# A change to a kernel

A Trainium2 kernel in raw Bass. Each change is traced through the code before it is run; then its result is given, and at the end why.

## The inputs

From the reference program:

~~~python
D_MODEL = 1024
BATCH = 1
SEQ = 512
DEPTH = 2
GRID_W = 64
CTX_LEN = 256
N_MIXERS = 2
N_MLA_LAYERS = (DEPTH + 1) // 2
N_CONV_LAYERS = DEPTH // 2
MLA_HEADS = 8
QK_NOPE = 128
QK_ROPE = 64
QK_DIM = QK_NOPE + QK_ROPE
V_DIM = 128
Q_LORA = 384
KV_LORA = 256
ROPE_FREQS = QK_ROPE // 4
ROPE_THETA = 10000.0
ATTN_SCALE = QK_DIM ** -0.5
Q_BLOCK = 128
CONV_WIDTH = 3
N_EXPERTS = 16
EC_CAPACITY = 2
D_EXPERT = 1024
EPS = 1e-6
ADA_INIT = 0.5
kernel_name = "hybrid_mla_shortconv_ecmoe_dit"
_drawn_inputs = setup_inputs
def setup_inputs(seed: int = 0) -> dict:
    key = jax.random.key(seed)
    ks = jax.random.split(key, 24)
    def nrm(k, shape, scale):
        return jax.random.normal(k, shape, jnp.float32) * scale
    return {
        "x": nrm(ks[0], (BATCH, SEQ, D_MODEL), 1.0),
        "c": nrm(ks[1], (BATCH, D_MODEL), 1.0),
        "ctx": nrm(ks[2], (BATCH, CTX_LEN, D_MODEL), 1.0),
        "c_ctx": nrm(ks[3], (D_MODEL,), 1.0),
        "norm_mix": 1.0 + nrm(ks[4], (DEPTH, D_MODEL), 0.1),
        "norm_ffn": 1.0 + nrm(ks[5], (DEPTH, D_MODEL), 0.1),
        "ada_w": nrm(ks[6], (DEPTH, D_MODEL, 6 * D_MODEL), ADA_INIT * D_MODEL ** -0.5),
        "ada_b": nrm(ks[7], (DEPTH, 6 * D_MODEL), 0.01),
        "mla_w_in": nrm(ks[8], (N_MLA_LAYERS, D_MODEL, Q_LORA + KV_LORA + QK_ROPE), D_MODEL ** -0.5),
        "mla_q_norm": 1.0 + nrm(ks[9], (N_MLA_LAYERS, Q_LORA), 0.1),
        "mla_w_qb": nrm(ks[10], (N_MLA_LAYERS, Q_LORA, MLA_HEADS * QK_DIM), Q_LORA ** -0.5),
        "mla_kv_norm": 1.0 + nrm(ks[11], (N_MLA_LAYERS, KV_LORA), 0.1),
        "mla_w_kvb": nrm(ks[12], (N_MLA_LAYERS, KV_LORA, MLA_HEADS * (QK_NOPE + V_DIM)), KV_LORA ** -0.5),
        "mla_q_gain": 1.0 + nrm(ks[13], (N_MLA_LAYERS, QK_DIM), 0.1),
        "mla_k_gain": 1.0 + nrm(ks[14], (N_MLA_LAYERS, QK_DIM), 0.1),
        "mla_w_out": nrm(ks[15], (N_MLA_LAYERS, MLA_HEADS * V_DIM, D_MODEL), (MLA_HEADS * V_DIM) ** -0.5),
        "conv_w_in": nrm(ks[16], (N_CONV_LAYERS, D_MODEL, 3 * D_MODEL), D_MODEL ** -0.5),
        "conv_w": nrm(ks[17], (N_CONV_LAYERS, CONV_WIDTH, D_MODEL), CONV_WIDTH ** -0.5),
        "conv_w_out": nrm(ks[18], (N_CONV_LAYERS, D_MODEL, D_MODEL), D_MODEL ** -0.5),
        "router_w": nrm(ks[19], (DEPTH, D_MODEL, N_EXPERTS), D_MODEL ** -0.5),
        "exp_w_gate": nrm(ks[20], (DEPTH, N_EXPERTS, D_MODEL, D_EXPERT), D_MODEL ** -0.5),
        "exp_w_up": nrm(ks[21], (DEPTH, N_EXPERTS, D_MODEL, D_EXPERT), D_MODEL ** -0.5),
        "exp_w_down": nrm(ks[22], (DEPTH, N_EXPERTS, D_EXPERT, D_MODEL), D_EXPERT ** -0.5),
    }
def setup_inputs(seed=0):
    import zlib
    import numpy as np
    out = dict(_drawn_inputs(seed))
    spreads = {}
    factors = {'ctx': 4.267,
     'ada_b': 3.113,
     'mla_q_norm': 8.0,
     'mla_kv_norm': 5.673,
     'mla_q_gain': 8.0,
     'mla_k_gain': 8.0,
     'norm_ffn': 4.217}
    for name, (base, spread) in spreads.items():
        noise = np.random.default_rng([zlib.crc32(name.encode()), seed]).standard_normal(out[name].shape)
        drawn = base * np.exp(spread * noise) if base else spread * noise
        out[name] = __import__('jax').numpy.asarray(drawn.astype(out[name].dtype))
    for name, factor in factors.items():
        out[name] = (out[name] * factor).astype(out[name].dtype)
    return out
~~~

## The kernel

This version passes the check below. Parts that the changes do not touch are left out, as marked.

~~~python
from contextlib import ExitStack
import numpy as np
import concourse.bass as bass
from concourse import mybir
F32 = mybir.dt.float32
U32 = mybir.dt.uint32
ALU = mybir.AluOpType
ACT = mybir.ActivationFunctionType
AX = mybir.AxisListType
P = 128
BANK = 512
GRID_W = 64
ROPE_THETA = 10000.0
EPS = 1e-6
EC_CAPACITY = 2
class Chain:
    def __init__(self, eng, sem):
        self.eng, self.sem, self.n = eng, sem, 0
    def link(self, ins):
        self.n = self.n + 1
        ins.then_inc(self.sem, 1)
        self.eng.wait_ge(self.sem, self.n)
# ... lines 23 to 25 left out
def first_then_loop(eng, body, n, last=0):
# ... lines 27 to 31 left out
def build(nc, x, c, ctx, c_ctx, norm_mix, norm_ffn, ada_w, ada_b, mla_w_in, mla_q_norm, mla_w_qb,
          mla_kv_norm, mla_w_kvb, mla_q_gain, mla_k_gain, mla_w_out, conv_w_in, conv_w, conv_w_out,
          router_w, exp_w_gate, exp_w_up, exp_w_down, ident_in, rope_in, tok_in, out):
    _, T, D = x.shape
    CX = ctx.shape[1]
    KEYS = CX + T
    KC = D // P
    XT, CT = T // P, CX // P
# ... lines 40 to 46 left out
    HEADS = mla_w_qb.shape[2] // QK
    PAIRS = HEADS // 2
    LAT = mla_w_in.shape[2]
    VD = mla_w_kvb.shape[2] // HEADS - NOPE
    E, FF = exp_w_gate.shape[1], exp_w_gate.shape[3]
    CAP = EC_CAPACITY * T // E
    SCALE = float(QK) ** -0.5
    HALF = D // 2
    SCR = KEYS // 2
    GROUP = 4 * BANK
    FIRST_LOADS = 4
    GROUPS = [(L, s) for L in range(2) for s in range(6 * D // GROUP)]
    UNITS = (len(GROUPS) - 1) * KC // 2
    assert VD == P and D == FF == 2 * BANK and T == BANK and CAP * 2 == P and D == KC * P and LAT == QL + KVL + ROPE
    es = ExitStack()
    with es:
        def sb(name, cols, dt=F32, rows=P):
            return es.enter_context(nc.sbuf_tensor(name, [rows, cols], dt))[:, :]
        def sem(name):
            return es.enter_context(nc.semaphore(name))
        R = [sb(f"ring{n}", KC * FF) for n in range(3)]
        W = sb("work", 22528)
        PS = es.enter_context(nc.psum_tensor("ps", [P, 8, BANK], F32))
        def view(t, lo, *dims):
            n = int(np.prod(dims))
            v = t[:, lo:lo + n]
            if len(dims) == 2:
                v = v.rearrange("p (a b) -> p a b", b=dims[1])
            if len(dims) == 3:
                v = v.rearrange("p (a b c) -> p a b c", b=dims[1], c=dims[2])
            return v
        ident = sb("ident", P)
# ... lines 79 to 83 left out
        cond_T = view(sb("cond_T", KC * 32), 0, KC, 32)
        eps = sb("eps", 1)
        ada_part = view(sb("ada_part", 2 * BANK), 0, 2, BANK)
        junk = ada_part.rearrange("p a b -> p (a b)")
        modv = [[view(sb(f"mod{L}{n}", 2 * KC * 2), 0, 2, KC, 2) for n in "mf"] for L in range(2)]
        scl = [[view(sb(f"scl{L}{n}", KC * 2), 0, KC, 2) for n in "mf"] for L in range(2)]
        gate_mix = [sb(f"gate_mix{L}", D) for L in range(2)]
        gate_ffn = [sb(f"gate_ffn{L}", HALF) for L in range(2)]
        router = [view(sb(f"router{L}", KC * E), 0, KC, E) for L in range(2)]
        rope_cs = view(sb("rope_cs", 2 * XT * 2 * 2 * RF), 0, 2, XT * 2, 2 * RF)
        rope_gain = view(W, 22272, 2, ROPE)
        gqk = sb("gqk", 1)
        stat = sb("stat", 96)
        smal = sb("smal", 64)
# ... lines 98 to 112 stand in the diff
        w_kvb = view(W, 4608, KVC, HEADS * (NOPE + VD))
        qlT = view(W, 8704, QC, T)
        kvlT = view(W, 10240, KVC, KEYS)
        krot = view(W, 11776, NT, ROPE)
        rows_in = view(W, 12288, NT, D)
# ... lines 118 to 122 left out
        qT = view(W, 16896, 2, T)
        qTr = view(W, 17920, T)
# ... lines 125 to 141 left out
        SLOT = 4 * FF
        SLOT_AT = [(W, 0), (W, SLOT), (W, 2 * SLOT), (R[1], SLOT), (R[0], 0), (R[0], SLOT), (R[1], 0), (R[2], 0), (R[2], SLOT)]
        SLOTS = len(SLOT_AT)
        slot_rows = [view(t, lo, 4, FF) for t, lo in SLOT_AT]
        slot_cols = [view(t, lo, KC, HALF) for t, lo in SLOT_AT]
        CONV_SLOT = {(1, 0): 6, (2, 0): 7, (0, 0): 8, (1, 1): 0, (2, 1): 1, (0, 1): 2}
        OUT_SLOT, HT1_SLOT = (4, 5), 3
# ... lines 149 to 151 left out
        def loads_of(L, n):
# ... lines 153 to 155 left out
            sl = slot_of(L, n)
            return before + sum(slot_of(0, m) == sl for m in range(CHUNKS)) + (sl != HT1_SLOT)
        def conv_loads(sl):
            return 1 + sum(slot_of(0, m) == sl for m in range(CHUNKS))
        hT1 = slot_cols[HT1_SLOT]
        xnc = view(W, 16384, XT, D)
        zT = view(W, 16384, KC, T)
        c_sb = view(W, 20480, 2, T)
        u_pad = view(W, 21504, T + 2)
        y_sb = ada_part[:, 0, :]
# ... lines 166 to 174 stand in the diff
        silu_a = view(W, 18944, BANK)
        hid = view(W, 19456, BANK)
        hidT = view(W, 19968, BANK)
        y_s = view(W, 20480, BANK)
        pick = view(W, 20992, T)
        tok_ids = ada_part[:, 0, :]
        cond_in, vec_in, misc_in = sem("cond_in"), sem("vec_in"), sem("misc_in")
        rows_in_s = [sem("ctx_in"), sem("x_in")]
        win_in, whead_in = sem("win_in"), sem("whead_in")
        mixw_in = [sem("mla_out_in")]
        xres_in = sem("xres_in")
        slot_in = [sem(f"slot_in{n}") for n in range(SLOTS)]
        silu_c, consts, setup_T, setup_out = (sem(n) for n in ("silu_c", "consts", "setup_T", "setup_out"))
        std_in, xn_in, inT, inT_a, inT_d = (sem(n) for n in ("std_in", "xn_in", "inT", "inT_a", "inT_d"))
        ada_in = [sem(f"ada_in{u}") for u in range(4)]
        unit_mm, unit_added, out_half_in = (sem(n) for n in ("unit_mm", "unit_added", "out_half_in"))
        unit_in = [sem("unit_in0"), sem("unit_in1")]
        ada_main, ada_rows, ada_sum, ada_out, mod_ready = (sem(n) for n in (
            "ada_main", "ada_rows", "ada_sum", "ada_out", "mod_ready"))
        lat_done, lat_a, lat_d, lat_std, lat_n, latT, latT_d, krot_ready = (sem(n) for n in (
            "lat_done", "lat_a", "lat_d", "lat_std", "lat_n", "latT", "latT_d", "krot_ready"))
        proj, proj_a, proj_d, sq_ready, ss_ready, std_ready, rk_ready, kn_ready, krs_ready = (sem(n) for n in (
            "proj", "proj_a", "proj_d", "sq_ready", "ss_ready", "std_ready", "rk_ready", "kn_ready", "krs_ready"))
        qg_ready, qrot_d, qrot_p, trn, trn_a, trn_d = (sem(n) for n in (
# ... lines 199 to 212 stand in the diff
         y_ok, pick_ok, spread, added) = layer_sems(
            "used", "tok_ok", "row_copied", "xs_in0_", "xs_in1_", "xs_T", "xs_mod",
            "silu_ok", "hid_ok", "hid_T", "hidT_ok", "y_ok", "pick_ok", "spread", "added")
        TILES = [CT + t for t in range(XT)] + list(range(CT))
        UP = UNITS // PAIRS
# ... lines 218 to 221 left out
        K_PARTS = [(0, 8), (8, 2 * NT)]
# ... lines 223 to 229 left out
        def quarter(rows, q):
            lo = (q // 4) * HALF + q % 4
            return rows[:, lo:lo + HALF - 3:4]
# ... lines 233 to 236 left out
        def _(sp):
            sp.dma_start(rows_in[:, 0:CT, :], ctx[0].rearrange("(t p) d -> p t d", p=P)).then_inc(rows_in_s[0], 16)
            sp.dma_start(rows_in[:, CT:NT, :], x[0].rearrange("(t p) d -> p t d", p=P)).then_inc(rows_in_s[1], 16)
            for u in range(FIRST_LOADS):
                if u == FIRST_LOADS - 1:
                    sp.wait_ge(vec_in, 16 * 11)
                sp.dma_start(first_ada[u], ada_w[0, 2 * u * P:(2 * u + 2) * P, 0:GROUP].rearrange("(k p) n -> p k n", p=P)
                             ).then_inc(ada_in[u], 16)
            sp.dma_start(w_in, mla_w_in[0].rearrange("(k p) n -> p k n", p=P)).then_inc(win_in, 16)
            for L in range(2):
                sp.dma_start(gate_mix[L], ada_b[L:L + 1, 2 * D:3 * D].to_broadcast([P, D])).then_inc(misc_in, 16)
# ... lines 248 to 253 left out
            for h in range(2):
                sp.dma_start(rope_gain[:, h, :], (mla_q_gain, mla_k_gain)[h][:, NOPE:QK].to_broadcast([P, ROPE])).then_inc(misc_in, 16)
# ... lines 256 to 258 left out
            sp.wait_ge(ada_main, FIRST_LOADS)
            sp.dma_start(w_kvb, mla_w_kvb[0].rearrange("(k p) n -> p k n", p=P)).then_inc(whead_in, 16)
            sp.dma_start(w_qb, mla_w_qb[0].rearrange("(k p) n -> p k n", p=P)).then_inc(whead_in, 16)
            sp.wait_ge(lat_done, NT)
            for n in range(UNITS):
                if n >= 2:
                    sp.wait_ge(unit_mm, n - 1)
# ... lines 266 to 269 left out
            def load_chunk(L, n):
                w, half = (exp_w_gate, exp_w_up, exp_w_down)[n % 6 // 2], n % 2
                sp.dma_start(slot_rows[slot_of(L, n)], w[L, n // 6][half * HALF:(half + 1) * HALF, :].rearrange("(p m) n -> p m n", m=4)
                             ).then_inc(slot_in[slot_of(L, n)], 16)
            def load_ring(L, n0):
                for n in range(n0, CHUNKS):
                    if n >= SLOTS:
                        sp.wait_ge(used[L], n - SLOTS + 1)
                    load_chunk(L, n)
            sp.wait_ge(proj, 10 * PAIRS)
            load_chunk(0, 0)
            load_chunk(0, 1)
            for h, done in ((0, mixw_in[0]), (1, out_half_in)):
                sp.wait_ge(unit_mm, UNITS - 1 + h)
                sp.dma_start(mla_out[h], mla_w_out[0, :, h * BANK:(h + 1) * BANK].rearrange("(k p) n -> p k n", p=P)
                             ).then_inc(done, 16)
            sp.wait_ge(krs_ready, PAIRS)
            load_chunk(0, 2)
            sp.wait_ge(trn, 8 * PAIRS)
            load_chunk(0, 3)
# ... lines 290 to 296 stand in the diff
                sp.dma_start(slot_cols[sl], conv_w_in[0, :, m * D + h * HALF:m * D + (h + 1) * HALF].rearrange("(k p) n -> p k n", p=P)
                             ).then_inc(slot_in[sl], 16)
            for n, (m, h) in enumerate(CONV_SLOT):
                sp.wait_ge(used[0], CHUNKS - SLOTS + n + 1)
                load_conv(m, h)
            for h in range(2):
                sp.wait_ge(used[0], CHUNKS - 1 + h)
                sp.dma_start(slot_cols[OUT_SLOT[h]], conv_w_out[0, :, h * HALF:(h + 1) * HALF].rearrange("(k p) n -> p k n", p=P)
                             ).then_inc(slot_in[OUT_SLOT[h]], 16)
            sp.wait_ge(conv_mm, KC // 2)
            for n in range(3):
                load_chunk(1, n)
# ... lines 309 to 316 stand in the diff
                sp.dma_start(out_rows[t * P:(t + 1) * P, :], acc[:, t, :]).then_inc(out_stored, 16)
            sp.wait_ge(out_stored, 16 * XT)
        @block.tensor
        def _(pe):
            mm, tr = nc.tensor.matmul, nc.tensor.transpose
            def ada_slices(bank, src, k0, first, last_k):
                for kk in range(2):
                    for g in range(4):
                        last = mm(PS[32 * g:32 * g + 32, bank, :], cond_T[:, k0 + kk, :], src[:, kk, g * BANK:(g + 1) * BANK],
                                  start=first and kk == 0, stop=last_k and kk == 1)
# ... lines 327 to 330 left out
            def ada_collect(c):
                L, part = GROUPS[c]
                sums = ada_part[:, c % 2, :]
                for q in range(4):
                    cols = sums[:, q * P:(q + 1) * P] if part == 0 else quarter(sums, q)
# ... lines 336 to 347 left out
            tr(PS[:, 7, 0:2 * KC], cond_rows[0:2 * KC, :], ident[0:2 * KC, 0:2 * KC]).then_inc(setup_T, 1)
# ... lines 349 to 407 left out
            def pair(i):
# ... lines 409 to 481 left out
                def probs_T(t):
                    for n, (b, parts) in enumerate(PT_PARTS):
                        pe.wait_ge(p_norm, 8 * i + 2 * t + 1 + max(j for j, q in parts))
                        if n == 1:
                            wait(pe, pT_d, 4 * i + t)
                        else:
                            wait(pe, pT_a, 8 * i + 2 * t + n // 2 - 1)
# ... lines 489 to 491 left out
                def values(m):
                    if m == 0:
                        pe.wait_ge(unit_added, UP * i + UP)
                    else:
                        pe.wait_ge(oT_ready, 2 * i + 1)
                    pe.wait_ge(pT_a, 8 * i + 4 * m + 4)
                    pe.wait_ge(pT_d, 4 * i + 2 * m + 2)
                    for j in range(2):
                        for q in range(NT):
                            last = mm(PS[:, 7, j * 2 * P:(j + 1) * 2 * P], kvtok[:, q, 256 * j + NOPE:256 * j + NOPE + VD],
# ... lines 502 to 512 left out
            for i in range(PAIRS):
                pair(i)
            def mixer_out(L):
                if L == 0:
# ... lines 517 to 564 stand in the diff
            def experts(L):
                def rows_T(e):
                    pe.wait_ge((xs_in0, xs_in1)[e % 2][L], 16 * (e // 2) + 16)
                    if e >= 1:
# ... lines 569 to 571 left out
                    for q in range(4):
                        last = tr(PS[:, 2, q * P:(q + 1) * P], quarter(xs[:, e % 2, :], q), ident)
                    last.then_inc(xs_T[L], 1)
                def halves(bank, lhsT, n0):
                    for j in range(2):
                        sl = slot_of(L, n0 + j)
                        pe.wait_ge(slot_in[sl], 16 * loads_of(L, n0 + j))
# ... lines 579 to 635 left out
            for n in range(KC):
                if n >= 2:
                    pe.wait_ge(z_ready, n - 1)
                for m in (1, 2, 0):
                    sl = CONV_SLOT[m, n // 4]
# ... lines 641 to 651 left out
        def _(act):
# ... lines 653 to 681 left out
            for g in range(KC):
                act.wait_ge(inT, g + 1)
                f(hT[:, g, CX:KEYS], PS[:, T_BANKS[g % 5], :], ACT.Identity, bias=modv[0][0][:, 0, g, 0:1],
                  scale=scl[0][0][:, g, 0:1]).then_inc(inT_a, 1)
# ... lines 686 to 703 left out
            def pair(i):
# ... lines 705 to 717 left out
                def square_k(m):
                    act.wait_ge(proj_a, 5 * i + 4 + m)
                    act.wait_ge(proj_d, 5 * i + 4 + m)
                    lo, hi = K_PARTS[m]
                    f(sqk[:, lo:hi, :], kvtok.rearrange("p t (h n) -> p (t h) n", h=2)[:, lo:hi, 0:NOPE],
                      ACT.Square).then_inc(sq_ready, 1)
                def root_k(m):
                    act.wait_ge(ss_ready, 3 * i + 2 + m)
                    lo, hi = K_PARTS[m]
                    f(smal[:, 16 + lo:16 + hi], smal[:, lo:hi], ACT.Sqrt, bias=eps, scale=1.0 / QK).then_inc(std_ready, 1)
# ... lines 728 to 743 left out
                def take_pT(t, j):
                    act.wait_ge(pT_done, 12 * i + 3 * t + 2 * j + 1)
                    f(pT[j][:, 0:4, t * P:(t + 1) * P], PS[:, 4 + 2 * j, :].rearrange("p (a b) -> p a b", a=4),
                      ACT.Copy).then_inc(pT_a, 1)
                def take_o(m):
                    act.wait_ge(pv_done, 2 * i + m + 1)
                    f(oT[:, 2 * i:2 * i + 2, m * 2 * P:(m + 1) * 2 * P], PS[:, 7, :].rearrange("p (a b) -> p a b", a=2),
                      ACT.Copy).then_inc(oT_ready, 1)
                for t in range(XT):
                    for j in range(2):
# ... lines 754 to 756 left out
                        f(prob[:, j, :].rearrange("p (a b) -> p a b", a=2), PS[:, 2 * j:2 * j + 2, 0:SCR], ACT.Exp,
                          bias=stat[:, 64 + j:65 + j], scale=SCALE, accum_out=stat[:, 68 + j:69 + j]).then_inc(exp_done, 1)
                        if t >= 1:
                            take_pT(t - 1, j)
                take_o(0)
                take_pT(XT - 1, 0)
                take_pT(XT - 1, 1)
                take_o(1)
# ... lines 765 to 781 stand in the diff
                    if e >= 1:
                        act.wait_ge(hid_ok[L], e)
                    f(silu_a, PS[:, 0, :], ACT.Silu).then_inc(silu_ok[L], 1)
                    act.wait_ge(hid_T[L], e + 1)
                    if e >= 1:
                        act.wait_ge(used[L], 6 * e)
                    f(hidT, PS[:, 3, :], ACT.Copy).then_inc(hidT_ok[L], 1)
            act.wait_ge(pv_done, HEADS)
            act.dma_start(acc, x[0].rearrange("(t p) d -> p t d", p=P)).then_inc(xres_in, 16)
            router_part(0)
            experts(0)
            f(stat[:, 95:96], eps, ACT.Sqrt)
            for t in range(XT):
                act.wait_ge(added[0], XT * (E - 1) + t + 1)
                own.link(f(junk, acc[:, t, :], ACT.Square, accum_out=stat[:, t:t + 1]))
                f(stat[:, 8 + t:9 + t], stat[:, t:t + 1], ACT.Sqrt, bias=eps, scale=1.0 / D).then_inc(x_final, 1)
            for g in range(KC):
                act.wait_ge(inT, 12 + g + 1)
                f(hT1[:, g, :], PS[:, g % 4, :], ACT.Identity, bias=modv[1][0][:, 0, g, 0:1],
                  scale=scl[1][0][:, g, 0:1]).then_inc(inT_a, 1)
            for n in range(KC):
# ... lines 803 to 805 left out
                f(c_sb[:, n % 2, :], PS[:, 3 * (n % 2) + 1, :], ACT.Copy).then_inc(c_copied, 1)
# ... lines 807 to 810 left out
        def _(dve):
# ... lines 812 to 814 left out
            v.memset(eps, EPS).then_inc(consts, 1)
# ... lines 816 to 820 left out
            for j in range(NT):
                v.tensor_scalar(rows_in[:, j, :], rows_in[:, j, :], stat[:, 8 + j:9 + j], None, ALU.mult).then_inc(xn_in, 1)
# ... lines 823 to 830 left out
            def ada_take(c):
# ... lines 832 to 834 left out
                for g in range(4):
# ... lines 836 to 841 left out
                    elif m == 0:
                        row = gate_mix[L][:, half * BANK:(half + 1) * BANK]
# ... lines 844 to 862 left out
            for n, j in enumerate(TILES):
                row = lat[:, n % 2, :]
# ... lines 865 to 899 left out
            def pair(i):
# ... lines 901 to 904 left out
                def add_unit(q):
# ... lines 906 to 912 left out
                    else:
                        dve.wait_ge(unit_added, n)
                        ins = v.tensor_tensor(sums, PS[:, PAIR_BANKS[q], :], sums, ALU.add)
# ... lines 916 to 939 left out
                def sum_k(m):
                    lo, hi = K_PARTS[m]
# ... lines 942 to 947 left out
                def scale_k(m):
                    lo, hi = K_PARTS[m]
# ... lines 950 to 953 left out
                    v.tensor_tensor(kk, kk, smal[:, 16 + lo:16 + hi].unsqueeze(2).to_broadcast([P, hi - lo, NOPE]),
                                    ALU.mult).then_inc(kn_ready, 1)
# ... lines 956 to 972 left out
                def norm(t, j):
                    dve.wait_ge(exp_done, 8 * i + 2 * t + j + 1)
                    own.link(v.reciprocal(stat[:, 70 + j:71 + j], stat[:, 68 + j:69 + j]))
                    v.tensor_scalar(prob[:, j, :], prob[:, j, :], stat[:, 70 + j:71 + j], None, ALU.mult).then_inc(p_norm, 1)
                def top(t, j):
# ... lines 978 to 980 left out
                    v.tensor_scalar(stat[:, 64 + j:65 + j], stat[:, 66 + j:67 + j], -SCALE, None, ALU.mult).then_inc(nmax, 1)
                def take_pT(t):
                    dve.wait_ge(pT_done, 12 * i + 3 * t + 2)
                    v.tensor_copy(pT_both[:, :, 4:6, t * P:(t + 1) * P],
                                  PS[:, 5, :].rearrange("p (j a b) -> p j a b", j=2, a=2)).then_inc(pT_d, 1)
                for t in range(XT):
                    top(t, 0)
                    top(t, 1)
# ... lines 989 to 993 left out
                        add_unit(BEHIND[t])
                take_pT(XT - 1)
            for i in range(PAIRS):
# ... lines 997 to 1058 stand in the diff
                    dve.wait_ge(xs_T[L], e + 1)
                    a = A[:, :, 0].rearrange("p (h q) -> p q h", h=2).unsqueeze(3).to_broadcast([P, 4, 2, CAP])
                    b = B[:, 0, :, 0].rearrange("p (h q) -> p q h", h=2).unsqueeze(3).to_broadcast([P, 4, 2, CAP])
                    own.link(v.tensor_tensor(xs_m.rearrange("p (q h m) -> p q h m", q=4, h=2),
                                             PS[:, 2, :].rearrange("p (q h m) -> p q h m", q=4, h=2), a, ALU.mult))
                    v.tensor_tensor(xsT[:, s, :].rearrange("p (q h m) -> p q h m", q=4, h=2),
                                    xs_m.rearrange("p (q h m) -> p q h m", q=4, h=2), b, ALU.add).then_inc(xs_mod[L], 1)
                def pick_rows(e):
                    if e == 0:
                        dve.wait_ge(tok_ok[L], 16 * 2)
                    else:
                        dve.wait_ge(spread[L], 2 * e)
                    v.tensor_scalar(pick, tok_ids, row_f[:, e:e + 1], None, ALU.is_equal).then_inc(pick_ok[L], 1)
                def add_rows(e, r):
                    dve.wait_ge(spread[L], 2 * e + r + 1)
                    for t in (2 * r, 2 * r + 1):
                        row = acc[:, t, :].rearrange("p (a b) -> p a b", a=2)
                        b = 4 + 2 * (t % 2)
                        v.tensor_tensor(row, PS[:, b:b + 2, :], row, ALU.add).then_inc(added[L], 1)
                modulate(0, 0)
                pick_rows(0)
                for e in range(E):
# ... lines 1081 to 1086 left out
                    v.tensor_tensor(hid, silu_a, PS[:, 1, :], ALU.mult).then_inc(hid_ok[L], 1)
# ... lines 1088 to 1093 left out
                    v.scalar_tensor_tensor(out=y_s, in0=PS[:, 2, :], scalar=gate_e[:, e:e + 1],
                                           in1=gate_ffn[L], op0=ALU.mult, op1=ALU.mult).then_inc(y_ok[L], 1)
# ... lines 1096 to 1099 left out
            for t in range(XT):
                dve.wait_ge(x_final, t + 1)
                own.link(v.reciprocal(stat[:, 8 + t:9 + t], stat[:, 8 + t:9 + t]))
                v.tensor_scalar(xnc[:, t, :], acc[:, t, :], stat[:, 8 + t:9 + t], None, ALU.mult).then_inc(xn_in, 1)
            v.memset(u_pad[:, 0:1], 0.0)
            own.link(v.memset(u_pad[:, T + 1:T + 2], 0.0))
            for n in range(KC):
# ... lines 1107 to 1115 left out
                v.tensor_tensor(zT[:, n, :], PS[:, 3 * (n % 2), :], y_sb, ALU.mult).then_inc(z_ready, 1)
# ... lines 1117 to 1119 left out
        def _(pool):
# ... lines 1121 to 1124 left out
            def pair(i):
# ... lines 1126 to 1131 left out
                g.tensor_tensor(t8[0], q5[:, :, :, 1, :], c8[0], ALU.mult)
                own.link(g.tensor_tensor(t8[1], q5[:, :, :, 0, :], c8[1], ALU.mult))
                g.tensor_tensor(o5[:, :, :, 1, :], t8[0], t8[1], ALU.add).then_inc(qrot_p, 1)
                pool.wait_ge(rk_ready, 2 * i + 2)
                g.tensor_tensor(kr_s.rearrange("p t (h n) -> p t h n", h=2),
                                krot.unsqueeze(2).to_broadcast([P, NT, 2, ROPE]),
                                smal[:, 16:28].rearrange("p (t h) -> p t h", h=2).unsqueeze(3).to_broadcast([P, NT, 2, ROPE]),
# ... lines 1139 to 1160 stand in the diff
                    s = e % 2
                    if e >= 2:
                        pool.wait_ge(xs_T[L], e - 1)
                    g.tensor_copy(row_in[s], row_no[:, e:e + 1]).then_inc(row_copied[L], 1)
                    pool.wait_ge(row_copied[L], e + 1)
# ... lines 1166 to 1181 stand in the diff
        "router_w", "exp_w_gate", "exp_w_up", "exp_w_down"]
def rope_tables(tokens, freqs):
    n = np.arange(tokens)
    pos = np.stack([n // GRID_W, n % GRID_W], axis=-1).astype(np.float32)
# ... lines 1186 to 1188 left out
def kernel(**inputs):
# ... lines 1190 to 1193 left out
    host["ident"] = np.eye(P, dtype=np.float32)
# ... lines 1195 to 1204 left out
~~~

## The check

Each version is built for the chip and then run in the instruction-level simulator with its race detector on. The run must end, and the outputs must be finite and agree with the reference within bounds. A version can fail by a data race, a semaphore race, a deadlock, NaN or inf, wrong values, a read of memory that it has not written, or a refusal by the build. The simulator fills memory that was never written with NaN and refuses most reads of bytes that still belong to an earlier tile.

## Change 1, to the kernel above

~~~diff
--- before.py
+++ after.py
@@ -98,15 +98,15 @@
         probs = sb("probs", E)
         aff = view(sb("aff", XT * E), 0, XT, E)
         affT = junk[0:E, :]
-        at = 18944
-        top_v = W[0:E, at:at + CAP]
-        top_i = W[0:E, at + CAP:at + 2 * CAP].bitcast(U32)
-        slots_i = W[0:E, at + P:at + 2 * P]
-        slots_v = W[0:E, at + 2 * P:at + 3 * P]
+        at = 21504
+        top_v = [W[0:E, at + n * CAP:at + (n + 1) * CAP] for n in range(2)]
+        top_i = [W[0:E, at + (2 + n) * CAP:at + (3 + n) * CAP].bitcast(U32) for n in range(2)]
+        rows_v, rows_f, rows_d, rows_m, slots_i, slots_v = (W[0:E, at + (2 + n) * P:at + (3 + n) * P] for n in range(6))
         row_no = sb("row_no", E, U32)
         gate_e = sb("gate_e", E)
         row_in = [sb(f"row_in{s}", 1, U32) for s in range(2)]
         row_f = sb("row_f", E)
+        lg_const, lg = sb("lg_const", E), sb("lg", E)
         xn_dram = nc.dram_tensor("xn_rows", (T, D), F32, kind="Internal").ap()
         out_rows = out.rearrange("a t d -> (a t) d")
         w_qb = view(W, 0, QC, HEADS * QK)
@@ -166,9 +166,9 @@
         w_out = [mla_out, [slot_cols[sl] for sl in OUT_SLOT]]
         mixT = [oT, zT]
         acc = view(W, 12288, XT, D)
-        mo_tmp, hf_tmp = ([view(t, lo + n * D, D) for t, lo in ((W, 16384), SLOT_AT[HT1_SLOT])] for n in range(2))
-        hfT = [view(t, lo + 2 * D, 2, KC * P) for t, lo in ((W, 16384), SLOT_AT[HT1_SLOT])]
-        xnt = view(W, 20480, 2, D)
+        mo_tmp = view(W, 20480, D)
+        xT = [view(t, lo, 2, KC * P) for t, lo in ((W, 16384), SLOT_AT[HT1_SLOT])]
+        xnt = [view(t, lo + 2 * D, 2, D) for t, lo in ((W, 16384), SLOT_AT[HT1_SLOT])]
         xs = view(W, 16384, 2, HALF)
         xs_m = view(W, 17408, HALF)
         xsT = view(W, 17920, 2, HALF)
@@ -199,14 +199,14 @@
             "qg_ready", "qrot_d", "qrot_p", "trn", "trn_a", "trn_d"))
         s_done, nmax, exp_done, p_norm, pT_done, pT_a, pT_d, pv_done, oT_ready = (sem(n) for n in (
             "s_done", "nmax", "exp_done", "p_norm", "pT_done", "pT_a", "pT_d", "pv_done", "oT_ready"))
-        dve_step, act_step, pool_step, turn = sem("dve_step"), sem("act_step"), sem("pool_step"), sem("turn")
+        dve_step, act_step, pool_step = sem("dve_step"), sem("act_step"), sem("pool_step")
         cv_mm, conv_mm, c_copied, z_ready, x_final = (sem(n) for n in ("cv_mm", "conv_mm", "c_copied", "z_ready", "x_final"))
-        out_stored = sem("out_stored")
+        out_stored, w_scaled = sem("out_stored"), sem("w_scaled")
         def layer_sems(*names):
             return [[sem(f"{n}{L}") for L in range(2)] for n in names]
-        (mo_done, mo_mul, x_new, x_std, xn_ready, xnT, hf_mul, hf_ready, lg_done, lg_neg, lg_exp, lg_aff,
-         affT_ps, affT_sb) = layer_sems("mo_done", "mo_mul", "x_new", "x_std", "xn_ready", "xnT", "hf_mul",
-                                        "hf_ready", "lg_done", "lg_neg", "lg_exp", "lg_aff", "affT_ps", "affT_sb")
+        (mo_done, x_new, sq, r_ok, xn_ready, xT_ps, xT_a, xT_d, cst_ps, cst_ok, lg_done, lg_neg, lg_exp, lg_aff,
+         affT_ps, affT_sb) = layer_sems("mo_done", "x_new", "sq", "r_ok", "xn_ready", "xT_ps", "xT_a", "xT_d", "cst_ps",
+                                        "cst_ok", "lg_done", "lg_neg", "lg_exp", "lg_aff", "affT_ps", "affT_sb")
         xn_st0, xn_st1, slots_f, slots_T, slots_ready = layer_sems(
             "xn_st0_", "xn_st1_", "slots_f", "slots_T", "slots_ready")
         (used, tok_ok, row_copied, xs_in0, xs_in1, xs_T, xs_mod, silu_ok, hid_ok, hid_T, hidT_ok,
@@ -290,7 +290,7 @@
             sp.wait_ge(pv_done, HEADS)
             load_chunk(0, 4)
             load_chunk(0, 5)
-            sp.wait_ge(mo_done[0], XT)
+            sp.wait_ge(mo_done[0], 2 * XT)
             load_ring(0, 6)
             def load_conv(m, h):
                 sl = CONV_SLOT[m, h]
@@ -309,8 +309,10 @@
             sp.wait_ge(conv_mm, KC)
             for n in range(3, 6):
                 load_chunk(1, n)
-            sp.wait_ge(mo_done[1], XT)
+            sp.wait_ge(mo_done[1], 2 * XT)
             sp.wait_ge(lg_done[1], XT)
+            sp.wait_ge(xn_st0[1], 16 * XT // 2)
+            sp.wait_ge(xn_st1[1], 16 * XT // 2)
             load_ring(1, 6)
             for t in range(XT):
                 sp.wait_ge(added[1], XT * (E - 1) + t + 1)
@@ -517,48 +519,75 @@
                     pe.wait_ge(mixw_in[0], 16)
                     pe.wait_ge(oT_ready, HEADS)
                 else:
-                    for sl in OUT_SLOT:
-                        pe.wait_ge(slot_in[sl], 16 * conv_loads(sl))
+                    pe.wait_ge(w_scaled, 2)
                     pe.wait_ge(z_ready, KC)
-                for t in range(XT + 3):
-                    if t < XT:
+                def product(t, h, ks):
+                    if ks[0] == 0:
                         if t >= 2:
-                            pe.wait_ge(x_std[L], t - 1)
-                        if L == 0 and t == 1:
-                            pe.wait_ge(ada_out, len(GROUPS))
-                        for h in range(2):
-                            if L == 0 and t == 0 and h == 1:
-                                pe.wait_ge(out_half_in, 16)
-                            for k in range(KC):
-                                last = mm(PS[:, 2 * (t % 2) + h, :], mixT[L][:, k, t * P:(t + 1) * P],
-                                          w_out[L][h][:, k, :], start=k == 0, stop=k == KC - 1)
+                            pe.wait_ge(sq[L], t - 1)
+                        if L == 0 and t == 0 and h == 1:
+                            pe.wait_ge(out_half_in, 16)
+                    for k in ks:
+                        last = mm(PS[:, 2 * (t % 2) + h, :], mixT[L][:, k, t * P:(t + 1) * P], w_out[L][h][:, k, :],
+                                  start=k == 0, stop=k == KC - 1)
+                    if ks[-1] == KC - 1:
                         last.then_inc(mo_done[L], 1)
-                    if L == 0 and t == 0:
-                        pe.wait_ge(pT_a, 8 * PAIRS)
-                        pe.wait_ge(pT_d, XT * PAIRS)
-                        pe.wait_ge(unit_added, UNITS)
+                def rows(t, h):
+                    pe.wait_ge(x_new[L], 2 * t + h + 1)
+                    if t >= 1:
+                        pe.wait_ge((xT_a, xT_d)[h][L], t)
+                    elif L == 0:
+                        pe.wait_ge(ada_out, len(GROUPS))
+                    for q in range(4):
+                        last = tr(PS[:, 4 + h, q * P:(q + 1) * P], quarter(acc[:, t, :], 4 * h + q), ident)
+                    last.then_inc(xT_ps[L], 1)
+                def logits(t, h):
+                    pe.wait_ge((xT_a, xT_d)[h][L], t + 1)
+                    if h == 0:
+                        pe.wait_ge(cst_ok[L], 2)
+                        if t >= 1:
+                            pe.wait_ge(lg_neg[L], t)
+                    for k in range(4 * h, 4 * h + 4):
+                        last = mm(PS[:, 6, 0:E], xT[L][:, t % 2, k * P:(k + 1) * P], router[L][:, k, :],
+                                  start=k == 0, stop=k == KC - 1)
+                    if h == 1:
+                        last.then_inc(lg_done[L], 1)
+                def gates_T(t):
+                    pe.wait_ge(lg_aff[L], t + 1)
+                    if t >= 1:
+                        pe.wait_ge(affT_sb[L], t)
+                    tr(PS[0:E, 7, 0:P], aff[:, t, :], ident).then_inc(affT_ps[L], 1)
+                first, second = range(KC // 2), range(KC // 2, KC)
+                for t in range(XT):
+                    product(t, 0, first)
+                    if t == 0:
+                        if L == 0:
+                            pe.wait_ge(pT_a, 8 * PAIRS)
+                            pe.wait_ge(pT_d, XT * PAIRS)
+                            pe.wait_ge(unit_added, UNITS)
+                        for k in range(KC):
+                            last = mm(PS[:, 6, E:2 * E], modv[L][1][:, 0, k, 0:1].to_broadcast([P, P]), router[L][:, k, :],
+                                      start=k == 0, stop=k == KC - 1)
+                        last.then_inc(cst_ps[L], 1)
+                    else:
+                        rows(t - 1, 1)
+                    product(t, 0, second)
+                    if t >= 1:
+                        logits(t - 1, 0)
+                        logits(t - 1, 1)
+                    product(t, 1, first)
+                    if t >= 1:
+                        gates_T(t - 1)
+                    elif L == 0:
+                        pe.wait_ge(cst_ok[0], 1)
                         ada_collect(PAIRS)
                         ada_collect(PAIRS + 1)
-                    if 1 <= t <= XT:
-                        v = t - 1
-                        pe.wait_ge(xn_ready[L], v + 1)
-                        pe.wait_ge(hf_mul[L], v)
-                        for k in range(KC):
-                            last = tr(PS[:, 4 + k // 4, (k % 4) * P:(k % 4 + 1) * P], quarter(xnt[:, v % 2, :], k), ident)
-                        last.then_inc(xnT[L], 1)
-                    if 2 <= t <= XT + 1:
-                        v = t - 2
-                        pe.wait_ge(hf_ready[L], v + 1)
-                        pe.wait_ge(lg_exp[L], v)
-                        for k in range(KC):
-                            last = mm(PS[:, 6, 0:E], hfT[L][:, v % 2, k * P:(k + 1) * P], router[L][:, k, :],
-                                      start=k == 0, stop=k == KC - 1)
-                        last.then_inc(lg_done[L], 1)
-                    if 3 <= t:
-                        v = t - 3
-                        pe.wait_ge(lg_aff[L], v + 1)
-                        pe.wait_ge(affT_sb[L], v)
-                        tr(PS[0:E, 7, 0:P], aff[:, v, :], ident).then_inc(affT_ps[L], 1)
+                    product(t, 1, second)
+                    rows(t, 0)
+                logits(XT - 1, 0)
+                rows(XT - 1, 1)
+                logits(XT - 1, 1)
+                gates_T(XT - 1)
                 pe.wait_ge(slots_f[L], 1)
                 tr(PS[:, 7, 0:E], slots_i, ident[0:E, 0:E])
                 tr(PS[:, 7, E:2 * E], slots_v, ident[0:E, 0:E]).then_inc(slots_T[L], 1)
@@ -765,17 +794,36 @@
             for i in range(PAIRS):
                 pair(i)
             def router_part(L):
-                for t in range(XT + 2):
-                    if t < XT:
-                        act.wait_ge(x_new[L], t + 1)
-                        own.link(f(PS[:, 2 * (t % 2):2 * (t % 2) + 2, :], acc[:, t, :].rearrange("p (a b) -> p a b", a=2), ACT.Square, accum_out=stat[:, t:t + 1]))
-                        f(stat[:, 8 + t:9 + t], stat[:, t:t + 1], ACT.Sqrt, bias=eps, scale=1.0 / D).then_inc(x_std[L], 1)
-                        act.wait_ge(xn_ready[L], t + 1)
-                        act.dma_start(xn_dram[t * P:(t + 1) * P, :], xnt[:, t % 2, :]).then_inc((xn_st0, xn_st1)[t % 2][L], 16)
+                def deviation(t):
+                    f(stat[:, 95:96], eps, ACT.Sqrt)
+                    act.wait_ge(x_new[L], 2 * t + 2)
+                    own.link(f(PS[:, 2 * (t % 2):2 * (t % 2) + 2, :], acc[:, t, :].rearrange("p (a b) -> p a b", a=2), ACT.Square,
+                               accum_out=stat[:, t:t + 1]))
+                    f(stat[:, 8 + t:9 + t], stat[:, t:t + 1], ACT.Sqrt, bias=eps, scale=1.0 / D).then_inc(sq[L], 1)
+                    f(stat[:, 95:96], eps, ACT.Exp)
+                def take_xT(t):
+                    act.wait_ge(xT_ps[L], 2 * t + 1)
                     if t >= 2:
-                        v = t - 2
-                        act.wait_ge(lg_neg[L], v + 1)
-                        f(probs, PS[:, 6, 0:E], ACT.Exp, bias=stat[:, 16:17], accum_out=stat[:, 17:18]).then_inc(lg_exp[L], 1)
+                        act.wait_ge(lg_done[L], t - 1)
+                    f(xT[L][:, t % 2, 0:HALF], PS[:, 4, :], ACT.Copy).then_inc(xT_a[L], 1)
+                def store_xn(t):
+                    act.wait_ge(r_ok[L], t + 1)
+                    if t >= 2:
+                        act.wait_ge((xn_st0, xn_st1)[t % 2][L], 16 * (t // 2))
+                    f(xnt[L][:, t % 2, :], acc[:, t, :], ACT.Copy, scale=stat[:, 8 + t:9 + t]).then_inc(xn_ready[L], 1)
+                    act.wait_ge(xn_ready[L], t + 1)
+                    act.dma_start(xn_dram[t * P:(t + 1) * P, :], xnt[L][:, t % 2, :]).then_inc((xn_st0, xn_st1)[t % 2][L], 16)
+                def exponent(t):
+                    act.wait_ge(lg_neg[L], t + 1)
+                    f(probs, lg, ACT.Exp, accum_out=stat[:, 17:18]).then_inc(lg_exp[L], 1)
+                for t in range(XT):
+                    if t >= 1:
+                        exponent(t - 1)
+                        store_xn(t - 1)
+                    take_xT(t)
+                    deviation(t)
+                exponent(XT - 1)
+                store_xn(XT - 1)
             def experts(L):
                 for e in range(E):
                     act.wait_ge(used[L], 6 * e + 2)
@@ -997,62 +1045,98 @@
                 pair(i)
             def router_part(L):
                 A = scl[L][1]
-                for t in range(XT + 3):
-                    if t < XT:
-                        dve.wait_ge(mo_done[L], t + 1)
-                        if t >= 1:
-                            dve.wait_ge(x_new[L], t)
-                        v.tensor_tensor(mo_tmp[L].rearrange("p (a b) -> p a b", a=2), PS[:, 2 * (t % 2):2 * (t % 2) + 2, :],
-                                        gate_mix[L].rearrange("p (a b) -> p a b", a=2), ALU.mult).then_inc(mo_mul[L], 1)
+                def add_mix(t, h):
+                    cols = slice(h * HALF, (h + 1) * HALF)
+                    row, prod = acc[:, t, cols], PS[:, 2 * (t % 2) + h, :]
+                    dve.wait_ge(mo_done[L], 2 * t + h + 1)
+                    if L == 0:
+                        own.link(v.tensor_tensor(mo_tmp[:, cols], prod, gate_mix[0][:, cols], ALU.mult))
+                        if t == 0 and h == 0:
+                            dve.wait_ge(xres_in, 16)
+                        prod = mo_tmp[:, cols]
+                    v.tensor_tensor(row, prod, row, ALU.add).then_inc(x_new[L], 1)
+                def root(t):
+                    dve.wait_ge(sq[L], t + 1)
+                    v.reciprocal(stat[:, 8 + t:9 + t], stat[:, 8 + t:9 + t]).then_inc(r_ok[L], 1)
+                def take_xT(t):
+                    dve.wait_ge(xT_ps[L], 2 * t + 2)
+                    v.tensor_copy(xT[L][:, t % 2, HALF:D], PS[:, 5, :]).then_inc(xT_d[L], 1)
+                def gates(t):
+                    dve.wait_ge(lg_done[L], t + 1)
+                    dve.wait_ge(r_ok[L], t + 1)
+                    own.link(v.scalar_tensor_tensor(out=lg, in0=PS[:, 6, 0:E], scalar=stat[:, 8 + t:9 + t], in1=lg_const,
+                                                    op0=ALU.mult, op1=ALU.add))
+                    own.link(v.tensor_reduce(stat[:, 16:17], lg, AX.X, ALU.max))
+                    v.tensor_scalar(lg, lg, stat[:, 16:17], None, ALU.subtract).then_inc(lg_neg[L], 1)
+                def weigh(t):
+                    dve.wait_ge(lg_exp[L], t + 1)
+                    own.link(v.reciprocal(stat[:, 19:20], stat[:, 17:18]))
+                    v.tensor_scalar(aff[:, t, :], probs, stat[:, 19:20], None, ALU.mult).then_inc(lg_aff[L], 1)
+                def take_gates(t):
+                    dve.wait_ge(affT_ps[L], t + 1)
+                    v.tensor_copy(affT[:, t * P:(t + 1) * P], PS[0:E, 7, 0:P]).then_inc(affT_sb[L], 1)
+                def best(n, r0, r1):
+                    if r0 == 0:
+                        dve.wait_ge(affT_sb[L], 2 * n + 2)
+                    for r in range(r0, r1):
+                        now, nxt = (affT[:, (r + m) % 2 * T + n * 2 * P:(r + m) % 2 * T + (n + 1) * 2 * P] for m in range(2))
+                        top = top_v[n][:, 8 * r:8 * r + 8]
+                        own.link(v.max(top, now))
+                        found = v.max_index(top_i[n][:, 8 * r:8 * r + 8], top, now)
+                        if r < CAP // 8 - 1:
+                            own.link(v.match_replace(nxt, top, now, -1.0))
+                        else:
+                            own.link(found)
+                def pair_of(t):
+                    return t.rearrange("p (a b) -> p a b", a=2)
+                dve.wait_ge(cst_ps[L], 1)
+                v.tensor_copy(lg_const, PS[:, 6, E:2 * E]).then_inc(cst_ok[L], 1)
+                v.tensor_tensor(router[L], router[L], A[:, :, 0:1].to_broadcast([P, KC, E]), ALU.mult).then_inc(cst_ok[L], 1)
+                for t in range(XT):
+                    add_mix(t, 0)
                     if L == 0 and t == 0:
                         ada_take(PAIRS)
                         ada_take(PAIRS + 1)
                         dve.wait_ge(mod_ready, 4)
-                    if 1 <= t <= XT:
-                        w = t - 1
-                        dve.wait_ge(xnT[L], w + 1)
-                        if w >= 1:
-                            dve.wait_ge(hf_ready[L], w)
-                        v.tensor_tensor(hf_tmp[L].rearrange("p (k m) -> p k m", k=KC),
-                                        PS[:, 4:6, :].rearrange("p a (k m) -> p (a k) m", k=4),
-                                        A[:, :, 0:1].to_broadcast([P, KC, P]), ALU.mult).then_inc(hf_mul[L], 1)
-                    if t < XT:
-                        dve.wait_ge(x_std[L], t + 1)
-                        if t >= 2:
-                            dve.wait_ge(xnT[L], t - 1)
-                            dve.wait_ge((xn_st0, xn_st1)[t % 2][L], 16 * (t // 2))
-                        own.link(v.reciprocal(stat[:, 8 + t:9 + t], stat[:, 8 + t:9 + t]))
-                        v.tensor_scalar(xnt[:, t % 2, :], acc[:, t, :], stat[:, 8 + t:9 + t], None, ALU.mult).then_inc(xn_ready[L], 1)
-                    if 2 <= t <= XT + 1:
-                        w = t - 2
-                        dve.wait_ge(lg_done[L], w + 1)
-                        own.link(v.tensor_reduce(stat[:, 18:19], PS[:, 6, 0:E], AX.X, ALU.max))
-                        v.tensor_scalar(stat[:, 16:17], stat[:, 18:19], -1.0, None, ALU.mult).then_inc(lg_neg[L], 1)
-                        dve.wait_ge(lg_exp[L], w + 1)
-                        own.link(v.reciprocal(stat[:, 19:20], stat[:, 17:18]))
-                        v.tensor_scalar(aff[:, w, :], probs, stat[:, 19:20], None, ALU.mult).then_inc(lg_aff[L], 1)
-                    if t >= 3:
-                        w = t - 3
-                        dve.wait_ge(affT_ps[L], w + 1)
-                        v.tensor_copy(affT[:, w * P:(w + 1) * P], PS[0:E, 7, 0:P]).then_inc(affT_sb[L], 1)
-                dve.wait_ge(affT_sb[L], XT)
-                for r in range(CAP // 8):
-                    now, nxt = (affT[:, (r + m) % 2 * T:((r + m) % 2 + 1) * T] for m in range(2))
-                    best = top_v[:, 8 * r:8 * r + 8]
-                    own.link(v.max(best, now))
-                    v.max_index(top_i[:, 8 * r:8 * r + 8], best, now)
-                    if r < CAP // 8 - 1:
-                        own.link(v.match_replace(nxt, best, now, -1.0))
-                    else:
-                        own.link(v.tensor_copy(slots_v[:, 0:CAP], top_v))
-                v.tensor_copy(slots_v[:, CAP:P], top_v)
-                v.tensor_scalar(slots_i[:, 0:CAP], top_i, 2.0, None, ALU.mult)
-                own.link(v.tensor_scalar(slots_i[:, CAP:P], top_i, 2.0, 1.0, ALU.mult, ALU.add))
+                    if t >= 1:
+                        gates(t - 1)
+                        if t == XT - 1:
+                            best(0, 3, 4)
+                        weigh(t - 1)
+                        if t == XT - 1:
+                            best(0, 4, 5)
+                        take_gates(t - 1)
+                    if t == XT - 1:
+                        best(0, 5, 8)
+                        rev = slice(CAP - 1, None, -1)
+                        v.tensor_copy(pair_of(rows_v), top_v[0][:, rev].unsqueeze(1).to_broadcast([E, 2, CAP]))
+                        for h in range(2):
+                            last = v.tensor_scalar(rows_f[:, h * CAP:(h + 1) * CAP], top_i[0][:, rev], 2.0, float(h), ALU.mult, ALU.add)
+                        own.link(last)
+                    add_mix(t, 1)
+                    if t == XT - 2:
+                        best(0, 0, 1)
+                    root(t)
+                    take_xT(t)
+                    if t == XT - 2:
+                        best(0, 1, 3)
+                gates(XT - 1)
+                weigh(XT - 1)
+                take_gates(XT - 1)
+                best(1, 0, CAP // 8)
+                for h in range(2):
+                    v.tensor_scalar(slots_i[:, h * CAP:(h + 1) * CAP], top_i[1], 2.0, float(4 * P + h), ALU.mult, ALU.add)
+                late = top_v[1].unsqueeze(1).to_broadcast([E, 2, CAP])
+                own.link(v.tensor_tensor(pair_of(rows_m), pair_of(rows_v), late, ALU.is_ge))
+                own.link(v.tensor_tensor(rows_d, rows_f, slots_i, ALU.subtract))
+                v.tensor_tensor(pair_of(slots_v), pair_of(rows_v), late, ALU.max)
+                own.link(v.tensor_tensor(rows_d, rows_d, rows_m, ALU.mult))
+                own.link(v.tensor_tensor(slots_i, slots_i, rows_d, ALU.add))
                 dve.sem_inc(slots_f[L], 1)
                 dve.wait_ge(slots_T[L], 1)
-                v.tensor_copy(row_no, PS[:, 7, 0:E])
+                v.tensor_copy(row_no, PS[:, 7, 0:E]).then_inc(slots_ready[L], 1)
                 v.tensor_copy(row_f, PS[:, 7, 0:E])
-                v.tensor_copy(gate_e, PS[:, 7, E:2 * E]).then_inc(slots_ready[L], 1)
+                v.tensor_copy(gate_e, PS[:, 7, E:2 * E])
             def experts(L):
                 A, B = scl[L][1], modv[L][1]
                 def modulate(e, s):
@@ -1139,22 +1223,6 @@
                                 ALU.mult).then_inc(krs_ready, 1)
             first_then_loop(pool, pair, PAIRS)
             own.n = base + PAIRS
-            def router_part(L):
-                B = modv[L][1]
-                if L == 0:
-                    pool.wait_ge(xres_in, 16)
-                for t in range(XT + 1):
-                    if t < XT:
-                        pool.wait_ge(mo_mul[L], t + 1)
-                        g.tensor_tensor(acc[:, t, :], acc[:, t, :], mo_tmp[L], ALU.add).then_inc(x_new[L], 1)
-                    if t >= 1:
-                        w = t - 1
-                        pool.wait_ge(hf_mul[L], w + 1)
-                        if w >= 2:
-                            pool.wait_ge(lg_done[L], w - 1)
-                        g.tensor_tensor(hfT[L][:, w % 2, :].rearrange("p (k m) -> p k m", k=KC),
-                                        hf_tmp[L].rearrange("p (k m) -> p k m", k=KC),
-                                        B[:, 0, :, 0:1].to_broadcast([P, KC, P]), ALU.add).then_inc(hf_ready[L], 1)
             def experts(L):
                 xn_half = xn_dram.rearrange("t (h d) -> (t h) d", h=2)
                 def gather(e):
@@ -1166,16 +1234,23 @@
                     g.indirect_dma_start(out=xs[:, s, :], out_offset=None, in_=xn_half,
                                          in_offset=bass.IndirectOffsetOnAxis(ap=row_in[s], axis=0)
                                          ).then_inc((xs_in0, xs_in1)[s][L], 16)
-                pool.wait_ge(slots_ready[L], 1)
-                for h in range(2):
-                    pool.dma_start(tok_ids[64 * h:64 * h + 64, :], tok_in[h:h + 1, :].to_broadcast([64, T])).then_inc(tok_ok[L], 16)
                 pool.wait_ge(xn_st0[L], 16 * XT // 2)
                 pool.wait_ge(xn_st1[L], 16 * XT // 2)
+                pool.wait_ge(slots_ready[L], 1)
                 for e in range(E):
                     gather(e)
-            router_part(0)
+                    if e == 1:
+                        for h in range(2):
+                            pool.dma_start(tok_ids[64 * h:64 * h + 64, :], tok_in[h:h + 1, :].to_broadcast([64, T])
+                                           ).then_inc(tok_ok[L], 16)
             experts(0)
-            router_part(1)
+            pool.wait_ge(ada_out, len(GROUPS))
+            for h in range(2):
+                sl = OUT_SLOT[h]
+                pool.wait_ge(slot_in[sl], 16 * conv_loads(sl))
+                g.tensor_tensor(slot_cols[sl], slot_cols[sl],
+                                gate_mix[1][:, h * HALF:(h + 1) * HALF].unsqueeze(1).to_broadcast([P, KC, HALF]),
+                                ALU.mult).then_inc(w_scaled, 1)
             experts(1)
 _INS = ["x", "c", "ctx", "c_ctx", "norm_mix", "norm_ffn", "ada_w", "ada_b", "mla_w_in", "mla_q_norm", "mla_w_qb",
         "mla_kv_norm", "mla_w_kvb", "mla_q_gain", "mla_k_gain", "mla_w_out", "conv_w_in", "conv_w", "conv_w_out",
~~~

### Trace

1. Hunks in order.
 - Scratch: `at = 21504`, two `top_v`/`top_i`, six P-wide rows, new `lg_const` and `lg`.
 - Views: `mo_tmp` at W 20480, `xT` and `xnt` in W 16384.. or slot 3.
 - Semaphores: `turn` goes; `w_scaled`, `sq`, `r_ok`, `xT_*`, `cst_*` come.
 - SP: `mo_done` waits become `2 * XT`; `xn_st0/1[1]` waits are added.
 - PE: half products (banks 0-3), raw row transposes (4, 5), logits and constant (6), gate transposes (7).
 - ACT: `deviation`, `take_xT`, `store_xn`, `exponent`.
 - DVE: residual add, scaled router, split top-k and merge.
 - Pool: router part removed, `w_out` scaled for layer 1, token load moved behind gather 1.

2. Space in W. `top_v` covers 21504..21632, `top_i` 21632..21760, and the six rows 21760..22528, exactly the end of 22528. `mo_tmp` is 20480..21504, `xT[0]` 16384..18432, `xnt[0]` 18432..20480; all disjoint. The old router buffers filled the same 16384..22528 during the products, so `oT` is not there. In layer 1, `u_pad` (21504..22018) is DVE's own and finished before `top_v`; `zT` (16384..20480) is untouched because `xT[1]` and `xnt[1]` sit in slot 3 and `mo_tmp` is used only for L == 0. SBUF grows by 128 bytes; printed tensors sum to 211472 of about 212,800, lines 79 to 83 are left out, so the total cannot be formed.

3. `mo_done` counts. `if ks[-1] == KC - 1` increments once per (t, h): 8 in all, matching `2 * XT`. DVE waits 2t+h+1: 1, 2, .. 8. The order is (t,0) then (t,1).

4. PE against DVE and ACT, t = 0, L = 0. The first half of product (0,0), then the constant into bank 6 after `pT_a` 32, `pT_d` 16, `unit_added` 20. DVE waits `cst_ps` 1, copies the constant, scales the router (`cst_ok` 2). PE finishes (0,0), starts (0,1), waits `cst_ok[0]` 1 and collects two groups. DVE does `add_mix(0, 0)` and takes them. PE ends (0,1), and `rows(0, 0)` waits `x_new` 1 and `ada_out` 6. ACT takes bank 4, then `deviation(0)` needs `x_new` 2, which `add_mix(0, 1)` gives. No cycle.

5. t = 1. `rows(0, 1)` gives `xT_ps` 2; DVE `root(0)` (`sq` 1) then `take_xT(0)` gives `xT_d` 1. `logits(0, 1)` gives `lg_done` 1, DVE `gates(0)` gives `lg_neg` 1, ACT `exponent(0)` gives `lg_exp` 1, `weigh(0)` gives `lg_aff` 1, PE `gates_T(0)` gives `affT_ps` 1, `take_gates(0)` follows. Only then does PE end product (1,1), which DVE wants next. `xT_ps` order is (0,0),(0,1),(1,0),(1,1), so the waits 2t+1 and 2t+2 are right.

6. t = 3 and the tail. `product(3, 0)` waits `sq` 2, from `deviation(1)`. After the loop PE runs `logits(3, 0)` on `xT_a` 4, `rows(3, 1)` on `x_new` 8 and `xT_d` 3, then `logits(3, 1)` and `gates_T(3)`. ACT reaches `exponent(3)` after `deviation(3)`, DVE reaches `gates(3)` after `take_xT(3)`. All end.

7. Can `xT` be overwritten under PE? ACT at t = 2 waits `lg_done` 1. DVE's `take_xT(2)` has no such wait, but `gates(1)` before it waited `lg_done` 2. Closed.

8. PSUM banks. Product t+2 waits `sq` t+1, behind both DVE reads and the ACT square into that pair. Banks 4 and 5 are guarded by `xT_a` and `xT_d`. Bank 6: `logits(0, 0)` opens a group after `cst_ok` 2 and, in layer 0, after `ada_out` 6, so clearing the bank's bits loses nothing; later ones wait `lg_neg`. Bank 7: `affT_sb`. After `slots_ready` moves to `row_no`, two DVE copies still read bank 7; PE reaches that bank again in the experts' output behind DVE's `pick_ok`/`y_ok` work, and `rows_T` writes bank 2. Closed as far as printed.

9. Does the constant read ready data? `modv[0][1]` and `scl[0][1]` belong to GROUPS 1 and 2, while `ada_take(PAIRS)` and the next are groups 4 and 5 of layer 1. `mod_ready` 4 is no longer waited before reading `A` in layer 0. Layer 0's groups are collected during the pairs; their writer and exact waits are in left-out lines, so nothing there is shown to fail. The value is right: `lg = r * (x @ (A * router)) + B @ router`, and the in-place scale waits for `cst_ps`.

10. Same-engine hazards on DVE. `lg_const` in layer 1 has no link, but `gates(0)` waits `lg_done`, behind PE's `cst_ok` 2. `best` begins on `affT_sb` 2 or 4, so the copies have landed. `max` is linked, and `max_index` is covered by the linked `match_replace` or by `own.link(found)`. In the merge, `rows_m` is linked after `slots_i`, and `rows_d` is linked each time. `lg` is rewritten only after `lg_exp`. `row_f` is unlinked before `pick_rows(0)`, but `modulate(0, 0)` stands between with its own link.

11. Merge values. `best(0, ..)` runs rounds 0, 1-2, 3, 4, 5-7: 8 rounds, 64 values from tokens 0..255; n = 1 does 256..511. Reversed A against B with `max` is the bitonic step and gives the top 64 of both. Indices: 2i+h, and 2i+512+h through `float(4 * P + h)`, which is 2*256. The mask picks the matching index. Slot order is immaterial. `affT` slices for n = 0 and n = 1 are disjoint, so round work overlaps no late gates.

12. Operands. `slice(CAP - 1, None, -1)` makes step -1; the Trainium skill counts -1 as a valid step for VectorE modes, and the builder's slicing is not shown. `ACT.Copy` with `scale=stat[...]`: the skill's ScalarE page lets scale be a per-partition pointer, though its activation-tables page says Copy gets its own operand handling. A stationary operand is broadcast with step 0. `scalar_tensor_tensor` has one PSUM input. None is shown illegal.

13. Stores and slots. `store_xn(2)` waits `xn_st0` 16 before reusing its buffer and waits `xn_ready` before the DMA. SP waits both at 32 before `load_ring(1, 6)` may refill slot 3, and `lg_done[1]` covers `xT[1]`. `silu_a` overwrites `xnt[0]` only behind a gather that waited both stores.

14. Pool. The scaling waits `ada_out` 6 for `gate_mix[1]` and `slot_in` for each output slot; PE waits `w_scaled` 2. Scaling output columns equals gating the product. Token load at e == 1: gathers 0 and 1 need no `xs_T`, and `pick_rows(0)` waits `tok_ok` 32; DVE finished with `affT` before `slots_ready`.

15. Weighing. Counts, banks and values close. The riskiest new access is DVE writing `xT` half 1 at t = 2, closed by `dve.wait_ge(lg_done[L], t + 1)` in `gates(1)`. What remains is the unseen readiness of layer 0's modulation and two operand forms the builder might refuse. The forecast is a pass.

Verdict before the run: it passes the check (chance of passing: 77 in 100).

### Result

The version passed the check. It also gave the right result on a Trainium2 chip.

## Why change 1 passed

A near version failed with a data race:

~~~text
PsumBankConflict: PSUM bank conflict (core 0): PE WRITE(ps) and the earlier DVE READ(ps) both use PSUM bank 4, partitions 0-31, and nothing orders them: the earlier instruction is DVE instruction #355 and engine PE is only synchronized with DVE instructions through #351.
Prior Instruction I-6625 : DVE TensorTensor out=[dt.float32@mod1f_set+8:[[32, 128], [1, 8]]] in=[dt.float32@ps_set+2144:[[4096, 128], [128, 4], [1, 2]], dt.float32@ffn_vec_set+36:[[48, 128], [1, 4], [0, 2]]] op=AluOpType.add  update:S[ada_out]++1
[cut]
~~~

From that version to this one:

~~~diff
--- before.py
+++ after.py
@@ -526,6 +526,4 @@
                         if t >= 2:
                             pe.wait_ge(sq[L], t - 1)
-                        if L == 0 and t == 1 and h == 0:
-                            pe.wait_ge(ada_out, len(GROUPS))
                         if L == 0 and t == 0 and h == 1:
                             pe.wait_ge(out_half_in, 16)
@@ -539,4 +537,6 @@
                     if t >= 1:
                         pe.wait_ge((xT_a, xT_d)[h][L], t)
+                    elif L == 0:
+                        pe.wait_ge(ada_out, len(GROUPS))
                     for q in range(4):
                         last = tr(PS[:, 4 + h, q * P:(q + 1) * P], quarter(acc[:, t, :], 4 * h + q), ident)
~~~

The tightest place is the first transpose into bank 4. `ada_collect(PAIRS)` and `ada_collect(PAIRS + 1)` put layer 1 modulation sums in PSUM. DVE reads them in `ada_take`, after `add_mix(0, 0)` has already raised `x_new` to 1. `rows(0, 0)` then writes `PS[:, 4 + h, ...]` with h = 0, and its `x_new` wait of 1 does not cover those reads. Because t is 0, the branch with `xT_a` and `xT_d` is skipped. What orders the write is `elif L == 0: pe.wait_ge(ada_out, len(GROUPS))`, a wait for 6, placed before the transposes.

The near version held that wait in `product`, under `t == 1 and h == 0`. `rows(t, 0)` closes iteration t, so `rows(0, 0)` was issued before `product(1, 0)` and therefore before the wait. The message names this: a DVE add reading `ps_set+2144`, which is bank 4 column 96, into `mod1f_set` with `update:S[ada_out]++1`, against a PE write. PE was synchronized only through #351, likely the `x_new` increment, while the read is #355.

The rule comes from the message and from the Trainium skill's page on PSUM: two engines must be ordered per bank and quadrant.

The trace in hindsight. The forecast was right. Step 4 holds the deciding fact, "`rows(0, 0)` waits `x_new` 1 and `ada_out` 6", but uses it only to rule out a cycle.

Step 8 is false: "Banks 4 and 5 are guarded by `xT_a` and `xT_d`". Those waits stand under `if t >= 1`; at t = 0 in layer 0 the guard is `ada_out` 6. Step 15 therefore names a DVE write of `xT` as the riskiest access and leaves bank 4 out.

The result settles the doubts of step 12 (step -1 slice, `ACT.Copy` with a pointer scale) and the space total of step 2. Step 9, on layer 0's modulation, and the bank 7 part of step 8 rested on left-out lines; the passing run reported neither.

To carry over. When a wait that frees a PSUM bank is moved while the loop issuing the work is reordered, find the first instruction in issue order that writes the bank and check that the wait precedes it, separately for the first trip where the steady-state guard is skipped.
